# Bidirectional state-space block and routed expert layer with adaptive normalization

A Trainium2 kernel in raw Bass, and a series of changes to it. Each change is traced through the code, then its result is given.

The kernel gives each engine its own instruction stream and orders the streams with counted semaphores. In the first phase the sync engine streams weight chunks through a three-slot `raw` ring. The scalar and vector engines split each projection chunk into `whi` and `wlo`, and the tensor engine projects while the previous group's state-space work runs beside it, with `ybuf` stored to `y_d` by the gpsimd engine and reloaded later by the sync engine. The second phase routes tokens to experts, gathers them into `xgT`, and loops over `nblk` blocks of 64 slots, loading `wg`, `wu` and `wd` per block and computing gate, up and down matmuls in `banks[0]` to `banks[3]`. In that loop `s_ld` announces weights, `s_use` announces finished matmuls, and `s_xe`, `s_gt`, `s_gs`, `s_hd`, `s_oA` and `s_oV` order the scalar and vector steps.

## The inputs

The reference program's inputs, by name, type and shape:

~~~text
x: float32 [1, 256, 2048]
c: float32 [1, 2048]
ctx: float32 [1, 256, 2048]
c_ctx: float32 [2048]
ada_w: float32 [1, 2048, 12288]
ada_b: float32 [1, 12288]
norm_g: float32 [1, 2, 2048]
ssm_w_in: float32 [1, 2048, 10368]
ssm_conv_w: float32 [1, 3, 6144]
ssm_conv_b: float32 [1, 6144]
ssm_a_log: float32 [1, 2, 64]
ssm_dt_bias: float32 [1, 2, 64]
ssm_d: float32 [1, 64]
ssm_norm_g: float32 [1, 4096]
ssm_w_out: float32 [1, 4096, 2048]
win_w_qkv: float32 [0, 2048, 3072]
win_q_g: float32 [0, 128]
win_k_g: float32 [0, 128]
win_sinks: float32 [0, 16]
win_w_out: float32 [0, 2048, 2048]
diff_w_qkv: float32 [0, 2048, 6144]
diff_q_g: float32 [0, 128]
diff_k_g: float32 [0, 128]
diff_lam: float32 [0, 4, 128]
diff_subln_g: float32 [0, 256]
diff_w_out: float32 [0, 2048, 2048]
moe_w_group: float32 [1, 2048, 4]
moe_b_group: float32 [1, 4]
moe_w_expert: float32 [1, 2048, 32]
moe_b_expert: float32 [1, 32]
moe_w_gate: float32 [1, 32, 2048, 512]
moe_w_up: float32 [1, 32, 2048, 512]
moe_w_down: float32 [1, 32, 512, 2048]
~~~

## The kernel

This version passes the check below. Parts that the changes do not touch are left out, as marked.

~~~python
from contextlib import ExitStack
import numpy as np
import concourse.bass as bass
from concourse import mybir
F32 = mybir.dt.float32
F32R = mybir.dt.float32r
I32 = mybir.dt.int32
U32 = mybir.dt.uint32
ALU = mybir.AluOpType
ACT = mybir.ActivationFunctionType
AX_X = mybir.AxisListType.X
P = 128
EPS = 1e-6
NEG = -1.0e30
CHUNKS = [("B", 0), ("C", 0), ("x", 0), ("z", 0), ("z", 1), ("x", 1), ("z", 2), ("z", 3), ("x", 2), ("x", 3)]
NCH = len(CHUNKS)
CONV_AT = {0: 0, 1: 1, 2: 2, 5: 3, 8: 4, 9: 5}
TURN_AT = {0: 0, 2: 1, 5: 2, 8: 3, 9: 4}
NCONV, NTURN = len(CONV_AT), len(TURN_AT)
TURN_BEFORE = {0: -1, 2: 1, 5: 0, 8: 2, 9: 3}
NADA = 8
LOADS = [t for n in range(NADA) for t in (("w", n), ("a", n))] + [("w", 8), ("w", 9)]
RAW = 3
SLOTS = 64
def build(nc, t):
    D = t["x"].shape[2]
    L = t["x"].shape[1]
    LC = t["ctx"].shape[1]
    T = L + LC
    KC = D // P
    TT = L // P
    DI = t["ssm_norm_g"].shape[1]
    IC = DI // P
    HEADS = t["ssm_d"].shape[1]
    CD = t["ssm_conv_w"].shape[2]
    GN = (CD - DI) // 2
    GROUPS = GN // P
    R = HEADS // GROUPS
    GC = IC // GROUPS
    NG, NE, EPG = t["moe_w_group"].shape[2], t["moe_w_expert"].shape[2], t["moe_w_expert"].shape[2] // t["moe_w_group"].shape[2]
    FF = t["moe_w_gate"].shape[3]
    FC = FF // P
    ROWS = 2 * L
    RPAD = ROWS + SLOTS
# ... lines 45 to 47 left out
    PRE = ADA1 + 1
    assert PRE % RAW == 0 and len(LOADS) % RAW == 0
    OUT0 = PRE + len(LOADS) * GROUPS
    M_OUT = 1 + NCH * GROUPS
    HALF = R // 2
    WC = 3 * P
# ... lines 54 to 60 left out
    def w_in_at(g, n):
        kind, c = CHUNKS[n]
        return {"z": Z0 + 512 * g + P * c, "x": X0 + 512 * g + P * c, "B": B0 + P * g, "C": C0 + P * g}[kind]
    def conv_col(g, n):
        kind, c = CHUNKS[n]
        return {"x": GC * g + c, "B": IC + g, "C": IC + GROUPS + g}[kind]
    with ExitStack() as ctx:
        def sb(name, shape, dt=F32):
            return ctx.enter_context(nc.sbuf_tensor(name, shape, dt))
        def sem(name):
            return ctx.enter_context(nc.semaphore(name))
# ... lines 72 to 97 left out
        KB = 1024
        base = (nc.sbuf_base + 63) // 64 * 64
        ARENA = 197 * KB
        arena = ctx.enter_context(nc.sbuf_tensor("arena", [P, (ARENA + 64) // 4], F32))
        def at(name, kb, shape, dt=F32):
            size = int(np.prod(shape[1:])) * 4
            assert kb * KB + size <= ARENA, name
            return nc.alloc_sbuf_tensor_at(name, shape, dt, offset=base + int(kb * KB))
# ... lines 106 to 145 left out
        h2T = at("h2T", 32, [P, KC, L])
        rw = at("rw", 188, [P, KC, NG + NE])
        rbias = at("rbias", 190.5, [P, NG + NE])
        iota_r = at("iota_r", 194, [P, RPAD])
        iota_e = at("iota_e", 51, [P, NE])
        rt = at("rt", 48, [P, TT, 11, NE])
        pick = at("pick", 186, [P, TT, 3, NE])
        rs = at("rs", 184, [P, 12, NE])
        ridx = at("ridx", 187, [P, TT, 2, 8], U32)
        onehot = at("onehot", 32, [P, TT, ROWS])
        wonehot = at("wonehot", 36, [P, TT, ROWS])
        oh_tmp = at("oh_tmp", 40, [P, TT, ROWS])
        outT = at("outT", 16, [P, KC, RPAD])
        xgT = at("xgT", 52, [P, KC, RPAD])
        wg = at("wg", 88, [P, KC, FF])
# ... lines 161 to 172 left out
        banks = [ctx.enter_context(nc.psum_tensor(f"bank{i}", [P, 512], F32)) for i in range(8)]
        TURN, CBK, STK = banks[3], banks[4], [banks[5], banks[4]]
        ADAK = banks[2]
        cum_d = nc.dram_tensor("cum_d", (P, L), F32, kind="Internal").ap()
        y_d = nc.dram_tensor("y_d", (DI, L), F32, kind="Internal").ap()
        mod_d = nc.dram_tensor("mod_d", (ADA2, P), F32, kind="Internal").ap()
# ... lines 179 to 214 left out
        s_dln = sem("s_dln")
        s_cumr = sem("s_cumr")
        s_dw = sem("s_dw")
        s_dec = sem("s_dec")
        s_dtT = sem("s_dtT")
        s_tokm = sem("s_tokm")
        s_bc = sem("s_bc")
        s_cb = sem("s_cb")
        s_cbm = sem("s_cbm")
        s_tg = sem("s_tg")
        s_ct2 = sem("s_ct2")
        s_seg = sem("s_seg")
        s_expw = sem("s_expw")
# ... lines 228 to 283 left out
        GATE, UP, DOWN = 1, 3, 5
# ... lines 285 to 294 left out
        def w_view(ring, slot):
            return ring[:, slot, :].rearrange("p (k n) -> p k n", k=KC)
        def raw_of(pos):
            return pos % RAW
        def raw_count(idx3, pos):
            return 16 * (idx3 + pos // RAW + 1)
        POS = {x: i for i, x in enumerate(LOADS)}
        def group_raw(g):
            return PRE // RAW + (len(LOADS) // RAW) * g
        @block.sync
        def _(sp):
# ... lines 306 to 329 left out
            sp.wait_ge(s_ada, ADA1 - RAW + 1)
            sp.dma_start(w_view(raw, ADA1 % RAW), w_in[:, :, DT0:DT0 + P]).then_inc(s_raw[ADA1 % RAW], 16)
            def slot_free(g, pos, first):
                if pos >= RAW:
                    (kind, n), bg = LOADS[pos - RAW], g
                elif not first:
                    (kind, n), bg = LOADS[pos - RAW + len(LOADS)], g - 1
                elif pos < RAW - 1:
                    sp.wait_ge(s_ada, ADA1 - (RAW - 1) + pos + 1)
                    return
                else:
                    sp.wait_ge(s_lo, 1)
                    return
                if kind == "w":
                    sp.wait_ge(s_lo, NCH * bg + (n + 2))
                else:
                    sp.wait_ge(s_ada, NADA * bg + (ADA1 + n + 1))
            def group_loads(g, first=False):
                for pos, (kind, n) in enumerate(LOADS):
                    slot_free(g, pos, first)
                    if kind == "w" and CHUNKS[n] == ("z", 0):
                        src = w_in[:, :, bass.ds(g * 256 + g * 256, P)]
                    elif kind == "w":
                        src = w_in[:, :, bass.ds(w_in_at(g, n), P)]
                    else:
                        src = ada_w[:, :, bass.ds(P * NADA * g + P * (ADA1 + n), P)]
                    sp.dma_start(w_view(raw, raw_of(pos)), src).then_inc(s_raw[raw_of(pos)], 16)
            group_loads(0, first=True)
            with sp.Fori(1, GROUPS) as g:
                group_loads(g)
            def y_load(g):
                for i in range(2):
                    sp.wait_ge(s_yst[i], 16 * 2 * (g + 1) + 16)
                sp.dma_start(yraw[:, GC * g:GC * g + GC, :],
                             y_d[512 * g:512 * g + 512, :].rearrange("(c p) t -> p c t", p=P)).then_inc(s_yld[g], 16)
            sp.wait_ge(s_win, M_OUT)
            for g in range(GROUPS - 1):
                y_load(g)
            for k in range(IC):
# ... lines 369 to 377 left out
                if k == 2:
                    y_load(GROUPS - 1)
                    sp.wait_ge(s_fin2, IC)
                    sp.dma_start(rw[:, :, 0:NG], t["moe_w_group"][0].rearrange("(k p) n -> p k n", p=P)).then_inc(s_rwl, 16)
                    sp.dma_start(rw[:, :, NG:NG + NE], t["moe_w_expert"][0].rearrange("(k p) n -> p k n", p=P)).then_inc(s_rwl, 16)
                    sp.dma_start(rbias[:, 0:NG], t["moe_b_group"][0].partition_broadcast(P)).then_inc(s_rwl, 16)
                    sp.dma_start(rbias[:, NG:NG + NE], t["moe_b_expert"][0].partition_broadcast(P)).then_inc(s_rwl, 16)
            sp.wait_ge(s_yl, IC)
            sp.dma_start(x1[:, :, :], t["x"][0].rearrange("(t p) d -> p t d", p=P)).then_inc(s_xres, 16)
            sp.wait_ge(s_tab, 1)
            nblk = sp.value_load(itab[0:1, 2 * P:2 * P + 1], min_val=1, max_val=P)
            with sp.Fori(0, nblk) as b:
                e = sp.value_load(itab[0:1, bass.ds(b, 1)], min_val=0, max_val=NE - 1)
                for u, (dst, src, n) in enumerate(((wg, w_gate, KC), (wu, w_up, KC), (wd, w_down, FC))):
                    for hf in range(2):
                        i = 2 * u + hf
                        sp.wait_ge(s_use[i], b + 1)
                        sp.dma_start(dst[:, hf * n // 2:(hf + 1) * n // 2, :],
                                     src[bass.ds(e, 1), :, hf * n // 2:(hf + 1) * n // 2, :].rearrange("o p c n -> (o p) c n")
                                     ).then_inc(s_ld[i], 16)
            for i in range(6):
                sp.wait_ge(s_use[i], nblk + 1)
            sp.dma_start(gate5_b[:, :], mod_d[3 * KC:4 * KC, :].rearrange("a b -> (a b)").partition_broadcast(P)).then_inc(s_g5, 16)
            for q in range(2 * TT * 2):
                tt, nb = q // 4, q % 4
                sp.wait_ge(s_f2, q + 1)
                sp.dma_start(t["out"][0, tt * P:(tt + 1) * P, nb * 512:nb * 512 + 512], fin[:, q % 2, :]).then_inc(s_out[q % 2], 16)
            for i in range(2):
                sp.wait_ge(s_out[i], 16 * TT * 2)
        @block.gpsimd
        def _(pool):
            pool.memset(ident[:, :], 0.0).then_inc(s_const, 1)
            pool.memset(ones[:, :], 1.0).then_inc(s_const, 1)
            pool.iota(pidx[:, :], pattern=[[0, 1]], base=0, channel_multiplier=1,
                      allow_small_or_imprecise_dtypes=True).then_inc(s_const, 1)
            pool.wait_ge(s_const, 3)
            pool.affine_select(out=ident[:, :], in_=ident[:, :], compare_op=ALU.not_equal, fill=1.0, base=0,
                               pattern=[[-1, P]], channel_multiplier=1).then_inc(s_const, 1)
            pool.affine_select(out=tri_up[:, :], in_=ones[:, :], compare_op=ALU.is_ge, fill=0.0, base=0,
                               pattern=[[1, P]], channel_multiplier=-1).then_inc(s_const, 1)
            pool.affine_select(out=tri_lo[:, :], in_=ones[:, :], compare_op=ALU.is_ge, fill=0.0, base=0,
                               pattern=[[-1, P]], channel_multiplier=1).then_inc(s_const, 1)
            pool.affine_select(out=strict[:, :], in_=ones[:, :], compare_op=ALU.is_gt, fill=0.0, base=0,
                               pattern=[[1, P]], channel_multiplier=-1).then_inc(s_strict, 1)
            pool.wait_ge(s_cumr, 1)
            for i in range(2):
                rows = slice(HEADS * i, HEADS * (i + 1))
                pool.dma_start(cum_d[rows, :], dtw[rows, 6, 0:L]).then_inc(s_yst[i], 16)
            for i in range(2):
                pool.wait_ge(s_yst[i], 16)
            def load_bc(s, hf):
                for d in range(2):
                    src = cum_d[bass.ds(R * s + (d * HEADS + HALF * hf), HALF), :].rearrange("a b -> (a b)").partition_broadcast(P)
                    dst = bc[:, d * HALF:(d + 1) * HALF, :].rearrange("p a b -> p (a b)")
                    pool.dma_start(dst, src).then_inc(s_bc, 16)
            def group_io(s):
                pool.wait_ge(s_seg, 2 * s + 1)
                pool.wait_ge(s_ebc, 2 * s + 1)
                load_bc(s, 1)
                for c in range(GC):
                    pool.wait_ge(s_fin2, GC * s + c + 1)
                    pool.dma_start(y_d[bass.ds(512 * s + P * c, P), :], ybuf[:, c % 2, :]).then_inc(s_yst[c % 2], 16)
            load_bc(0, 0)
            with pool.Fori(0, GROUPS - 1) as s:
                group_io(s)
                pool.wait_ge(s_seg, 2 * s + 2)
                pool.wait_ge(s_ebc, 2 * s + 2)
                load_bc(s + 1, 0)
            group_io(GROUPS - 1)
            pool.wait_ge(s_a2r, 1)
            pool.dma_start(mod_d[:, :], a2row[:, :]).then_inc(s_mod, 16)
            pool.wait_ge(s_mod, 16)
            pool.wait_ge(s_fin2, IC)
            for i, dst in enumerate((gate_b, shift_b, scale_b)):
                pool.dma_start(dst[:, :], mod_d[KC * i:KC * i + KC, :].rearrange("a b -> (a b)").partition_broadcast(P)).then_inc(s_modb, 16)
            pool.wait_ge(s_wo, IC)
            pool.iota(iota_r[:, :], pattern=[[1, RPAD]], base=0, channel_multiplier=0,
                      allow_small_or_imprecise_dtypes=True).then_inc(s_iota, 1)
            pool.iota(iota_e[:, :], pattern=[[1, NE]], base=0, channel_multiplier=0,
                      allow_small_or_imprecise_dtypes=True).then_inc(s_iota, 1)
            pool.memset(xgT[:, :, ROWS:RPAD], 0.0).then_inc(s_pad, 1)
        @block.scalar
        def _(act):
            act.wait_ge(s_pk, 1)
            act.activation(cth[:, :, :], cvec[:, :, :], ACT.Tanh).then_inc(s_cth, 1)
            act.wait_ge(s_x, 32)
            for tt in range(4):
                if tt > 0:
                    act.wait_ge(s_ssq, tt)
                act.activation(sqr0[:, :], xrows[:, tt, :], ACT.Square, accum_out=ssq[:, tt:tt + 1]).then_inc(s_ssq, 1)
            act.wait_ge(s_mean, 1)
            act.activation(rms[:, 0:4], ssq[:, 4:8], ACT.Sqrt).then_inc(s_rms, 1)
            act.wait_ge(s_rstd, 1)
            for tt in range(4):
                act.activation(xrows[:, tt, :], xrows[:, tt, :], ACT.Copy, scale=rstd[:, tt:tt + 1]).then_inc(s_xn, 1)
# ... lines 473 to 475 left out
            def conv_hi(g, n):
                m = NCH * g + (n + 1)
                pos = POS[("w", n)]
                act.wait_ge(s_raw[raw_of(pos)], raw_count(group_raw(g), pos))
                if not (isinstance(g, int) and g == 0 and n == 0):
                    act.wait_ge(s_win, m - 1)
                act.activation(whi[:, (n + 1) % 2, :], raw[:, raw_of(pos), :], ACT.Copy).then_inc(s_hi, 1)
            act.wait_ge(s_raw[ADA1 % RAW], 16 * (ADA1 // RAW + 1))
            act.activation(whi[:, 0, :], raw[:, ADA1 % RAW, :], ACT.Copy).then_inc(s_hi, 1)
            conv_hi(0, 0)
            act.wait_ge(s_dtx, 1)
            act.activation(dtw[:, 1, :], dtw[:, 0, :], ACT.Abs).then_inc(s_dabs, 1)
            act.wait_ge(s_dabs, 1)
            act.activation(dtw[:, 1, :], dtw[:, 1, :], ACT.Exp, scale=-1.0).then_inc(s_dexp, 1)
            act.wait_ge(s_pack, 16 * 13)
            act.activation(arate[:, :], alog[:, :], ACT.Exp).then_inc(s_dexp, 1)
            act.wait_ge(s_du, 1)
            act.activation(dtw[:, 3, :], dtw[:, 2, :], ACT.Ln).then_inc(s_dln, 1)
            act.wait_ge(s_cumr, 1)
            act.activation(dtw[:, 7, 0:LC], dtw[:, 6, L:T], ACT.Exp, scale=-1.0, bias=tot[:, 0:1]).then_inc(s_dw, 1)
            def tanh_of(g, n):
                w = T if CHUNKS[n][0] in "Bx" else L
                act.wait_ge(s_drain, NCH * g + (n + 1))
                act.activation(th[:, n % 2, 0:w], cv[:, n % 2, 0:w], ACT.Tanh).then_inc(s_th, 1)
            def turn_store(g, n):
                i = TURN_AT[n]
                act.wait_ge(s_T, NTURN * g + (i + 1))
                if n == 0:
                    act.activation(btok[:, :, :], TURN[:, 0:2 * P].rearrange("p (t n) -> p t n", t=2), ACT.Copy).then_inc(s_Tev, 1)
                else:
                    c = CHUNKS[n][1]
                    act.activation(xtok[:, :, P * c:P * c + P], TURN[:, :].rearrange("p (t n) -> p t n", t=4), ACT.Copy).then_inc(s_Tev, 1)
            def decays(s, hf):
                i = 2 * s + (hf + 1)
                act.wait_ge(s_seg, i)
                act.activation(wts[:, :, :], wts[:, :, :], ACT.Exp).then_inc(s_expw, 1)
                act.wait_ge(s_bc, 32 * i)
                if hf == 1:
                    act.wait_ge(s_y, GC * s + 2)
                act.activation(ce[:, :, :], bc[:, :, :], ACT.Exp).then_inc(s_ebc, 1)
            def steps(g, w, ssd):
                s = g - 1
                for n in range(NCH):
# ... lines 519 to 529 left out
                    if w and n in CONV_AT:
# ... lines 531 to 537 left out
                        act.activation(cv[:, n % 2, 0:width], banks[(n + 1) % 2][:, 0:width], ACT.Identity,
                                       scale=tapc[:, 1, bass.ds(col, 1)], bias=tapc[:, 3, bass.ds(col, 1)]).then_inc(s_cvA, 1)
                    if ssd and n == 0:
                        turn_store(s, 8)
                    if ssd and n == 1:
                        turn_store(s, 9)
                    if ssd and n == 2:
                        act.wait_ge(s_st, s + 1)
                        act.activation(st[:, 0, :], STK[0][:, :], ACT.Copy)
                        act.activation(st[:, 1, :], STK[1][:, :], ACT.Copy).then_inc(s_stev, 1)
                    if w and n in (2, 4, 7):
                        turn_store(g, {2: 0, 4: 2, 7: 5}[n])
# ... lines 550 to 553 left out
            steps(GROUPS, False, True)
            act.wait_ge(s_y, IC)
            for k in range(IC):
                g = k // GC
# ... lines 558 to 564 left out
            for k in range(IC):
# ... lines 566 to 568 left out
                if k >= 2:
                    act.wait_ge(s_wo, k - 1)
                act.activation(whi[:, m % 2, :], raw[:, (OUT0 + k) % RAW, :], ACT.Copy).then_inc(s_hi, 1)
            for tt in range(TT):
                act.wait_ge(s_x1, 4 * (tt + 1))
                act.wait_ge(s_ssq, 4 + tt)
                act.activation(sqr1[:, :], x1[:, tt, :], ACT.Square, accum_out=ssq[:, 2 + tt:3 + tt]).then_inc(s_ssq, 1)
            act.wait_ge(s_mean, 3)
            act.activation(rms[:, 6:8], ssq[:, 4:6], ACT.Sqrt).then_inc(s_rms, 1)
# ... lines 578 to 588 left out
                act.wait_ge(s_xg, k + 1)
                act.activation(xgT[:, k, 0:ROWS], banks[4 + k % 4][:, :], ACT.Copy).then_inc(s_xgA, 1)
            act.wait_ge(s_tab, 1)
            nblk = act.value_load(itab[0:1, 2 * P:2 * P + 1], min_val=1, max_val=P)
            with act.Fori(0, nblk) as b:
                start = act.value_load(itab[0:1, bass.ds(b + P, 1)], min_val=0, max_val=ROWS)
                act.wait_ge(s_use[GATE], b + 2)
                act.activation(gtanh[:, :, :], banks[0][:, 0:FC * SLOTS].rearrange("p (f n) -> p f n", f=FC), ACT.Tanh, scale=0.5).then_inc(s_gt, 1)
                act.wait_ge(s_use[DOWN], b + 2)
                act.activation(outT[:, 0:KC // 2, bass.ds(start, SLOTS)],
                               banks[2][:, :].rearrange("p (c n) -> p c n", c=KC // 2), ACT.Copy).then_inc(s_oA, 1)
            act.wait_ge(s_use[DOWN], nblk + 1)
            for q in range(ROWS // P * 4):
                act.wait_ge(s_fT, q + 1)
                act.activation(ys[:, q // 4, (q % 4) * 512:(q % 4) * 512 + 512], banks[q % 2][:, :], ACT.Copy).then_inc(s_fTe, 1)
        @block.vector
        def _(dve):
            chained = [0]
            def ch(ins):
                chained[0] += 1
                ins.then_inc(s_v, 1)
                dve.wait_ge(s_v, chained[0])
# ... lines 611 to 617 left out
            dve.scalar_tensor_tensor(cvec[:, :, :], cth[:, :, :], 1.0, cvec[:, :, :], ALU.add, ALU.mult).then_inc(s_cvec, 1)
            dve.wait_ge(s_ssq, 4)
            dve.tensor_scalar(ssq[:, 4:8], ssq[:, 0:4], 1.0 / D, EPS, ALU.mult, ALU.add).then_inc(s_mean, 1)
            dve.wait_ge(s_rms, 1)
# ... lines 622 to 640 left out
            def lo(m, slot, raw_tile, free=True):
                dve.wait_ge(s_hi, m + 1)
                if free:
                    dve.wait_ge(s_win, m - 1)
                dve.tensor_tensor(wlo[:, slot, :], raw_tile, whi[:, slot, :].bitcast(F32), ALU.subtract).then_inc(s_lo, 1)
            def conv_lo(g, n):
                lo(NCH * g + (n + 1), (n + 1) % 2, raw[:, raw_of(POS[("w", n)]), :],
                   free=not (isinstance(g, int) and g == 0 and n == 0))
            lo(0, 0, raw[:, ADA1 % RAW, :], free=False)
            conv_lo(0, 0)
            X, E, U, LN, SP_, LA, CUM, WX = range(8)
            dve.wait_ge(s_win, 1)
            dve.wait_ge(s_pack, 16 * 13)
            dve.tensor_scalar(dtw[:, X, :], banks[0][:, :], dtb[:, 0:1], None, ALU.add).then_inc(s_dtx, 1)
            dve.wait_ge(s_dtx, 1)
            dve.wait_ge(s_dexp, 2)
            dve.tensor_scalar(dtw[:, U, :], dtw[:, E, :], 1.0, None, ALU.add).then_inc(s_du, 1)
            dve.wait_ge(s_du, 1)
            ch(dve.tensor_scalar(dtw[:, SP_, :], dtw[:, U, :], 1.0, None, ALU.is_equal))
# ... lines 660 to 672 left out
            dve.tensor_copy(tot[0:64, :], dtw[0:64, CUM, T - 1:T])
            dve.tensor_copy(tot[64:128, :], dtw[64:128, CUM, L:L + 1]).then_inc(s_cumr, 1)
            dve.wait_ge(s_dw, 1)
            dve.tensor_tensor(dtw[:, WX, 0:LC], dtw[:, WX, 0:LC], dtw[:, SP_, L:T], ALU.mult).then_inc(s_dec, 1)
            dve.wait_ge(s_dtT, 1)
            tk = tokm[:, :, :, :].rearrange("p a d h -> p (a d h)")
# ... lines 679 to 700 left out
            def skip_term(g, n):
                c = CHUNKS[n][1]
                dve.wait_ge(s_prod, NCH * g + (n + 1))
                dve.tensor_scalar(dx[:, c, :], slx[:, n % 2, 0:L], dcol[:, bass.ds(GC * g + c, 1)], None, ALU.mult).then_inc(s_dx, 1)
            def differences(s, hf):
                i = 2 * s + (hf + 1)
                dve.wait_ge(s_bc, 32 * i)
                if hf == 1:
                    dve.wait_ge(s_y, GC * s + 2)
                for d in range(2):
                    for r in range(HALF):
                        q = d * HALF + r
                        j0, j1 = (tokg[:, 2 + j, d, HALF * hf + r:HALF * hf + r + 1] for j in range(2))
                        if d == 0:
                            a, b = (0, 2 * P, 0, L), (2 * P, WC, P, L)
                        else:
                            a, b = (0, P, 0, P), (P, WC, 0, L)
                        for (o0, o1, i0, i1), cj in ((a, j0), (b, j1)):
                            last = dve.tensor_scalar(wts[:, q, o0:o1], bc[:, q, i0:i1], cj, 0.0, ALU.subtract, ALU.min)
                last.then_inc(s_seg, 1)
            def weights(s, hf):
                i = 2 * s + (hf + 1)
                dve.wait_ge(s_expw, i)
                dve.wait_ge(s_cbm, s + 1)
                for d in range(2):
                    w = wts[:, d * HALF:(d + 1) * HALF, :]
                    last = dve.tensor_tensor(w, w, cbm[:, d:d + 1, :].broadcast_to([P, HALF, WC]), ALU.mult)
                last.then_inc(s_wts, 1)
                dve.wait_ge(s_ebc, i)
                dve.wait_ge(s_ct2, s + 1)
                dve.tensor_tensor(ce[:, :, :], ce[:, :, :], cT2[:, :].unsqueeze(1).broadcast_to([P, R, L]), ALU.mult).then_inc(s_ce, 1)
            def scaled_x(s):
                dve.wait_ge(s_Tev, NTURN * s + NTURN)
                dve.wait_ge(s_tg, s + 1)
                def by(k, d):
                    return tokg[:, k:k + 2, d, :].unsqueeze(3).broadcast_to([P, 2, R, 64])
                def heads(v):
                    return v.rearrange("p t (r e) -> p t r e", r=R)
                lat, con = heads(xtok[:, 0:2, :]), heads(xtok[:, 2:4, :])
                dve.tensor_tensor(heads(xdtf[:, :, :]), lat, by(0, 0), ALU.mult)
                dve.tensor_tensor(heads(xwf[:, :, :]), con, by(4, 0), ALU.mult)
                dve.tensor_tensor(lat, lat, by(0, 1), ALU.mult)
                dve.tensor_tensor(con, con, by(4, 1), ALU.mult).then_inc(s_xd, 1)
            def finish(s, c):
                dve.wait_ge(s_y, GC * s + (c + 1))
                dve.wait_ge(s_dx, GC * s + (c + 1))
                dve.wait_ge(s_yst[c % 2], 32 * s + (16 * (c // 2) + 16))
                dve.tensor_tensor(ybuf[:, c % 2, :], banks[6 + c % 2][:, 0:L], dx[:, c, :], ALU.add).then_inc(s_fin1, 1)
                dve.wait_ge(s_fin1, GC * s + (c + 1))
                dve.tensor_tensor(ybuf[:, c % 2, :], ybuf[:, c % 2, :], zs[:, c, :], ALU.mult).then_inc(s_fin2, 1)
            def masked(g):
                dve.wait_ge(s_cb, g + 1)
                c0, c1 = CBK[:, 0:L], CBK[:, L:2 * L]
                dve.tensor_tensor(cbm[:, 0, 0:P], c0[:, 0:P], tri_up[:, :], ALU.mult)
                dve.tensor_copy(cbm[:, 0, P:2 * P], c0[:, P:L])
                dve.tensor_tensor(cbm[:, 0, 2 * P:WC], c1[:, P:L], tri_up[:, :], ALU.mult)
                dve.tensor_tensor(cbm[:, 1, 0:P], c0[:, 0:P], tri_lo[:, :], ALU.mult)
                dve.tensor_copy(cbm[:, 1, P:2 * P], c1[:, 0:P])
                dve.tensor_tensor(cbm[:, 1, 2 * P:WC], c1[:, P:L], tri_lo[:, :], ALU.mult).then_inc(s_cbm, 1)
# ... lines 760 to 777 left out
            def steps(g, w, ssd):
                s = g - 1
                for n in range(NCH):
# ... lines 781 to 784 left out
                    if ssd and n == 0:
                        dve.tensor_copy(tokg[:, :, :, :], tokm[:, :, :, bass.ds(R * s, R)]).then_inc(s_tg, 1)
                        dve.wait_ge(s_prod, NCH * s + 2)
                        dve.tensor_copy(cT2[:, :], cT[:, :]).then_inc(s_ct2, 1)
# ... lines 789 to 812 left out
                    if w and n == 9:
                        dve.wait_ge(s_ada, NADA * g + (ADA1 + NADA))
                        dve.tensor_tensor(ada2[:, bass.ds(NADA * g, NADA)], ADAK[:, 128:128 + NADA],
                                          packs[:, 0, bass.ds(NADA * g + ADA1, NADA)], ALU.add).then_inc(s_adaev, 1)
                    if w:
                        drain(g, n)
# ... lines 819 to 839 left out
            for k in range(IC):
# ... lines 841 to 843 left out
                m = M_OUT + k
                dve.wait_ge(s_hi, m + 1)
                if k >= 2:
                    dve.wait_ge(s_wo, k - 1)
# ... lines 848 to 853 left out
            for q in range(8):
# ... lines 855 to 858 left out
                dve.tensor_tensor(x1[:, tt, nb], x1[:, tt, nb], h2[:, tt, nb], ALU.add).then_inc(s_x1, 1)
            dve.wait_ge(s_ssq, 6)
            dve.tensor_scalar(ssq[:, 4:6], ssq[:, 2:4], 1.0 / D, EPS, ALU.mult, ALU.add).then_inc(s_mean, 1)
            dve.wait_ge(s_rms, 3)
# ... lines 863 to 874 left out
            for tt in range(TT):
# ... lines 876 to 895 left out
                for i in range(2):
                    ch(dve.tensor_scalar(pick[:, tt, i, :], iota_e[:, :], rt[:, tt, 6, i:i + 1], None, ALU.is_equal))
                dve.tensor_tensor(pick[:, tt, 2, :], pick[:, tt, 0, :], pick[:, tt, 1, :], ALU.add).then_inc(s_pick, 1)
            CNT, START, NB, BEND, BBEG, OH, OFF, COL, T0 = range(9)
            dve.wait_ge(s_rank, 1)
# ... lines 901 to 917 left out
            ch(dve.tensor_scalar(rs[:, COL, 1:2], rs[:, COL, 1:2], float(ROWS), None, ALU.min))
            dve.tensor_copy(rs[:, COL, 2:3], rs[:, BEND, NE - 1:NE]).then_inc(s_tabc, 1)
            dve.wait_ge(s_tabr, 1)
            dve.tensor_copy(itab[0:1, :], banks[3][0:1, 0:3 * P]).then_inc(s_tab, 1)
# ... lines 922 to 950 left out
            start0 = dve.value_load(itab[0:1, P:P + 1], min_val=0, max_val=ROWS)
            dve.tensor_copy(xe[:, :, :], xgT[:, :, bass.ds(start0, SLOTS)]).then_inc(s_xe, 1)
            with dve.Fori(0, nblk) as b:
                start = dve.value_load(itab[0:1, bass.ds(b + P, 1)], min_val=0, max_val=ROWS)
                after = dve.value_load(itab[0:1, bass.ds(b + (P + 1), 1)], min_val=0, max_val=ROWS)
                dve.wait_ge(s_gt, b + 1)
                dve.scalar_tensor_tensor(gsil[:, :, :].rearrange("p f n -> p (f n)"), gtanh[:, :, :].rearrange("p f n -> p (f n)"), 1.0,
                                         banks[0][:, 0:FC * SLOTS], ALU.add, ALU.mult).then_inc(s_gs, 1)
                dve.wait_ge(s_use[UP], b + 2)
                dve.wait_ge(s_gs, b + 1)
                dve.scalar_tensor_tensor(hdn[:, :, :].rearrange("p f n -> p (f n)"), gsil[:, :, :].rearrange("p f n -> p (f n)"), 0.5,
                                         banks[1][:, 0:FC * SLOTS], ALU.mult, ALU.mult).then_inc(s_hd, 1)
                dve.tensor_copy(xe[:, :, :], xgT[:, :, bass.ds(after, SLOTS)]).then_inc(s_xe, 1)
                dve.wait_ge(s_use[DOWN], b + 2)
                dve.tensor_copy(outT[:, KC // 2:KC, bass.ds(start, SLOTS)],
                                banks[3][:, :].rearrange("p (c n) -> p c n", c=KC // 2)).then_inc(s_oV, 1)
            dve.wait_ge(s_g5, 16)
            for q in range(8):
                tt, nb = q // 4, slice(q % 4 * 512, q % 4 * 512 + 512)
                dve.wait_ge(s_fy, q + 1)
# ... lines 971 to 976 left out
        def _(pe):
# ... lines 978 to 997 left out
            def project(bank, slot, width, inc, k_wait=None):
                wh, wl = w_view(whi, slot), w_view(wlo, slot)
                for k in range(KC):
                    if k_wait:
                        pe.wait_ge(s_hl, k + 1)
                    pe.matmul(bank[:, 0:width], wh[:, k, :], hTh[:, k, 0:width], start=(k == 0), stop=False)
                    pe.matmul(bank[:, 0:width], wh[:, k, :], hTl[:, k, 0:width], start=False, stop=False)
                    last = pe.matmul(bank[:, 0:width], wl[:, k, :], hTh[:, k, 0:width], start=False, stop=(k == KC - 1))
                last.then_inc(inc, 1)
# ... lines 1007 to 1015 left out
            def turn(g, n):
                i = NTURN * g + TURN_AT[n]
                pe.wait_ge(s_prod, NCH * g + (n + 1))
                if not (isinstance(g, int) and g == 0 and n == 0):
                    pe.wait_ge(s_Tev, i)
                if n == 0:
                    tiles = [(0, L), (1, L + P)]
                else:
                    tiles = [(q, P * q) for q in range(4)]
                for q, a in tiles:
                    last = pe.transpose(TURN[:, P * q:P * q + P], slx[:, n % 2, a:a + P], ident[:, :])
                last.then_inc(s_T, 1)
            def states(s):
                pe.wait_ge(s_xd, s + 1)
                pe.wait_ge(s_cbm, s + 1)
                for d in range(2):
                    for j in range(2):
                        rhs = xwf[:, j, :] if d == 0 else xtok[:, 2 + j, :]
                        last = pe.matmul(STK[d][:, :], btok[:, j, :], rhs, start=(j == 0), stop=(j == 1))
                last.then_inc(s_st, 1)
            def y_chunk(s, c):
                hf = c // 2
                pe.wait_ge(s_wts, 2 * s + (hf + 1))
                pe.wait_ge(s_ce, 2 * s + (hf + 1))
                pe.wait_ge(s_stev, s + 1)
                if c >= 2:
                    pe.wait_ge(s_fin1, GC * s + (c - 1))
                for r in (2 * c, 2 * c + 1):
                    o = banks[6 + c % 2][64 * (r % 2):64 * (r % 2) + 64, 0:L]
                    hs = slice(64 * r, 64 * r + 64)
                    for d in range(2):
# ... lines 1047 to 1051 left out
                        else:
                            pe.matmul(o[:, 0:P], xtok[:, 0, hs], wts[:, q, 0:P], start=False, stop=False)
                            last = pe.matmul(o, xtok[:, 1, hs], wts[:, q, P:WC], start=False, stop=True)
                last.then_inc(s_y, 1)
            def c_times_b(g):
                pe.wait_ge(s_bT, g + 1)
                pe.wait_ge(s_prod, NCH * g + 2)
                if not (isinstance(g, int) and g == 0):
                    pe.wait_ge(s_stev, g)
                for j in range(2):
                    last = pe.matmul(CBK[:, L * j:L * j + L], bT[:, P * j:P * j + P], cT[:, :], start=True, stop=True)
                last.then_inc(s_cb, 1)
            def steps(g, w, ssd):
                s = g - 1
                for n in range(NCH):
                    if w:
                        m = NCH * g + (n + 1)
                        pe.wait_ge(s_hi, m + 1)
                        pe.wait_ge(s_lo, m + 1)
                        if isinstance(g, int) and g == 0 and n == 0:
# ... lines 1072 to 1105 left out
            pe.wait_ge(s_adaev, GROUPS)
            pe.wait_ge(s_stev, GROUPS)
            for k in range(IC):
                pe.wait_ge(s_ysq, k + 1)
# ... lines 1110 to 1128 left out
            for k in range(KC):
                if k >= 2:
                    pe.wait_ge(s_h2tV if k % 2 == 0 else s_h2tA, k // 2)
                for tt in range(TT):
                    last = pe.transpose(banks[k % 2][:, P * tt:P * tt + P], h2[:, tt, P * k:P * k + P], ident[:, :])
# ... lines 1134 to 1146 left out
            pe.matmul(banks[2][:, 2 * NE:3 * NE], ones[:, :], pick[:, 0, 2, :], start=True, stop=False)
            pe.matmul(banks[2][:, 2 * NE:3 * NE], strict[:, :], pick[:, 1, 2, :], start=False, stop=True).then_inc(s_rank, 1)
            pe.wait_ge(s_tabc, 1)
            for i in range(3):
# ... lines 1151 to 1153 left out
            for k in range(KC):
                if k >= 4:
                    pe.wait_ge(s_xgV if k % 2 == 0 else s_xgA, (k - 4) // 2 + 1)
                for tt in range(TT):
                    last = pe.matmul(banks[4 + k % 4][:, :], h2[:, tt, k:D:KC], onehot[:, tt, :], start=(tt == 0), stop=(tt == TT - 1))
# ... lines 1159 to 1162 left out
                    for tt in range(TT):
                        last = pe.transpose(banks[q][:, 256 * i + P * tt:256 * i + P * tt + P],
                                            wonehot[:, tt, P * (2 * q + i):P * (2 * q + i) + P], ident[:, :])
                last.then_inc(s_gTp, 1)
            pe.wait_ge(s_gTv, 2)
            pe.wait_ge(s_tab, 1)
            for i in range(6):
                pe.sem_inc(s_use[i], 1)
            nblk = pe.value_load(itab[0:1, 2 * P:2 * P + 1], min_val=1, max_val=P)
            with pe.Fori(0, nblk) as b:
                for u, (w, bank) in enumerate(((wg, banks[0]), (wu, banks[1]))):
                    if u == 0:
                        pe.wait_ge(s_xe, b + 1)
                    for hf in range(2):
                        pe.wait_ge(s_ld[2 * u + hf], b * 16 + 16)
                        for f in range(FC):
                            for k in range(hf * KC // 2, (hf + 1) * KC // 2):
                                last = pe.matmul(bank[:, SLOTS * f:SLOTS * f + SLOTS], w[:, k, P * f:P * f + P], xe[:, k, :],
                                                 start=(hf == 0 and f == 0 and k == 0), stop=(k == KC - 1), skip_group_check=True)
                        last.then_inc(s_use[2 * u + hf], 1)
                pe.wait_ge(s_hd, b + 1)
                for hf in range(2):
                    pe.wait_ge(s_ld[4 + hf], b * 16 + 16)
                    for f in range(hf * FC // 2, (hf + 1) * FC // 2):
                        for c in range(KC):
                            last = pe.matmul(banks[2 + c // 8][:, SLOTS * (c % 8):SLOTS * (c % 8) + SLOTS], wd[:, f, P * c:P * c + P],
                                             hdn[:, f, :], start=(f == 0 and c % 8 == 0), stop=(f == FC - 1), skip_group_check=True)
                    last.then_inc(s_use[4 + hf], 1)
            pe.wait_ge(s_oA, nblk)
            pe.wait_ge(s_oV, nblk)
            for q in range(4 * ROWS // P):
                if q >= 2:
# ... lines 1195 to 1207 left out
_USED = ["x", "c", "ctx", "c_ctx", "ada_w", "ada_b", "norm_g", "ssm_w_in", "ssm_conv_w", "ssm_conv_b", "ssm_a_log",
         "ssm_dt_bias", "ssm_d", "ssm_norm_g", "ssm_w_out", "moe_w_group", "moe_b_group", "moe_w_expert", "moe_b_expert",
         "moe_w_gate", "moe_w_up", "moe_w_down"]
def kernel(**inputs):
# ... lines 1212 to 1217 left out
    for name in _USED:
        a = _np.ascontiguousarray(inputs[name])
        arrays[f"in_{name}"] = a
        t[name] = nc.dram_tensor(f"in_{name}", a.shape, _mybir.dt.from_np(a.dtype), kind="ExternalInput").ap()
    shape = _np.shape(inputs["x"])
    t["out"] = nc.dram_tensor("out_0", shape, _mybir.dt.float32, kind="ExternalOutput").ap()
# ... lines 1224 to 1227 left out
~~~

## The check

Each version is built for the chip and then run in the instruction-level simulator with its race detector on. The run must end, and the outputs must be finite and agree with the reference within bounds. A version can fail by a data race (a PSUM bank conflict among them), a semaphore race, a deadlock, NaN or inf, wrong values, a read of memory that it has not written, or a refusal by the build. The simulator fills memory that was never written with NaN and refuses most reads of bytes that still belong to an earlier tile.

## Change 1, to the kernel above

~~~diff
--- before.py
+++ after.py
@@ -1173,6 +1173,9 @@
                 for u, (w, bank) in enumerate(((wg, banks[0]), (wu, banks[1]))):
                     if u == 0:
                         pe.wait_ge(s_xe, b + 1)
+                        pe.wait_ge(s_gs, b)
+                    else:
+                        pe.wait_ge(s_hd, b)
                     for hf in range(2):
                         pe.wait_ge(s_ld[2 * u + hf], b * 16 + 16)
                         for f in range(FC):
@@ -1181,6 +1184,8 @@
                                                  start=(hf == 0 and f == 0 and k == 0), stop=(k == KC - 1), skip_group_check=True)
                         last.then_inc(s_use[2 * u + hf], 1)
                 pe.wait_ge(s_hd, b + 1)
+                pe.wait_ge(s_oA, b)
+                pe.wait_ge(s_oV, b)
                 for hf in range(2):
                     pe.wait_ge(s_ld[4 + hf], b * 16 + 16)
                     for f in range(hf * FC // 2, (hf + 1) * FC // 2):
~~~

The change adds waits on `s_gs`, `s_hd`, `s_oA` and `s_oV` to the tensor engine's block loop, ahead of the gate, up and down matmuls. Two things are to be checked: whether each count of `b` is reached without needing work that the tensor engine issues after that wait, and whether the counts cover every earlier read of `banks[0]` to `banks[3]` before it is overwritten.

In trip `b` the tensor engine issues gate, up and down matmuls in that order, and each new wait asks for `b` increments, one per earlier block. `s_gs` of block `b - 1` follows the tanh that raises `s_gt`, and that tanh waits on `s_use[GATE]`. With the start value 1 from `pe.sem_inc(s_use[i], 1)`, its count stands for block `b - 1`'s own gate matmuls. In the same way `s_hd` needs that block's up matmuls, and `s_oA` and `s_oV` need its down matmuls. All of these stand earlier on the tensor queue, so no circle forms, and at trip 0 every count is 0.

`banks[0]` is read into `gtanh` and then into `gsil`; the second read waits for `s_gt` and raises `s_gs`, so `s_gs` covers both. `banks[1]` is read into `hdn` under `s_hd`, `banks[2]` by the scalar copy under `s_oA`, and `banks[3]` by the vector copy under `s_oV`. An increment attached to an engine instruction fires on its completion. Block `b` therefore overwrites each bank after block `b - 1` has read it.

Verdict: it passes the check.

Result: the version passed the check.

## Change 2, on top of change 1

This one passes the check and is taken as given; some later changes start from it.

~~~diff
--- before.py
+++ after.py
@@ -218,6 +218,7 @@
         s_dec = sem("s_dec")
         s_dtT = sem("s_dtT")
         s_tokm = sem("s_tokm")
+        s_cum = sem("s_cum")
         s_bc = sem("s_bc")
         s_cb = sem("s_cb")
         s_cbm = sem("s_cbm")
@@ -359,7 +360,7 @@
                 group_loads(g)
             def y_load(g):
                 for i in range(2):
-                    sp.wait_ge(s_yst[i], 16 * 2 * (g + 1) + 16)
+                    sp.wait_ge(s_yst[i], 16 * 2 * (g + 1))
                 sp.dma_start(yraw[:, GC * g:GC * g + GC, :],
                              y_d[512 * g:512 * g + 512, :].rearrange("(c p) t -> p c t", p=P)).then_inc(s_yld[g], 16)
             sp.wait_ge(s_win, M_OUT)
@@ -391,12 +392,12 @@
                 for u, (dst, src, n) in enumerate(((wg, w_gate, KC), (wu, w_up, KC), (wd, w_down, FC))):
                     for hf in range(2):
                         i = 2 * u + hf
-                        sp.wait_ge(s_use[i], b + 1)
+                        sp.wait_ge(s_use[i], b)
                         sp.dma_start(dst[:, hf * n // 2:(hf + 1) * n // 2, :],
                                      src[bass.ds(e, 1), :, hf * n // 2:(hf + 1) * n // 2, :].rearrange("o p c n -> (o p) c n")
                                      ).then_inc(s_ld[i], 16)
             for i in range(6):
-                sp.wait_ge(s_use[i], nblk + 1)
+                sp.wait_ge(s_use[i], nblk)
             sp.dma_start(gate5_b[:, :], mod_d[3 * KC:4 * KC, :].rearrange("a b -> (a b)").partition_broadcast(P)).then_inc(s_g5, 16)
             for q in range(2 * TT * 2):
                 tt, nb = q // 4, q % 4
@@ -420,11 +421,8 @@
             pool.affine_select(out=strict[:, :], in_=ones[:, :], compare_op=ALU.is_gt, fill=0.0, base=0,
                                pattern=[[1, P]], channel_multiplier=-1).then_inc(s_strict, 1)
             pool.wait_ge(s_cumr, 1)
-            for i in range(2):
-                rows = slice(HEADS * i, HEADS * (i + 1))
-                pool.dma_start(cum_d[rows, :], dtw[rows, 6, 0:L]).then_inc(s_yst[i], 16)
-            for i in range(2):
-                pool.wait_ge(s_yst[i], 16)
+            pool.dma_start(cum_d[:, :], dtw[:, 6, 0:L]).then_inc(s_cum, 16)
+            pool.wait_ge(s_cum, 16)
             def load_bc(s, hf):
                 for d in range(2):
                     src = cum_d[bass.ds(R * s + (d * HEADS + HALF * hf), HALF), :].rearrange("a b -> (a b)").partition_broadcast(P)
@@ -592,12 +590,13 @@
             nblk = act.value_load(itab[0:1, 2 * P:2 * P + 1], min_val=1, max_val=P)
             with act.Fori(0, nblk) as b:
                 start = act.value_load(itab[0:1, bass.ds(b + P, 1)], min_val=0, max_val=ROWS)
-                act.wait_ge(s_use[GATE], b + 2)
+                act.wait_ge(s_use[GATE], b + 1)
+                act.wait_ge(s_gs, b)
                 act.activation(gtanh[:, :, :], banks[0][:, 0:FC * SLOTS].rearrange("p (f n) -> p f n", f=FC), ACT.Tanh, scale=0.5).then_inc(s_gt, 1)
-                act.wait_ge(s_use[DOWN], b + 2)
+                act.wait_ge(s_use[DOWN], b + 1)
                 act.activation(outT[:, 0:KC // 2, bass.ds(start, SLOTS)],
                                banks[2][:, :].rearrange("p (c n) -> p c n", c=KC // 2), ACT.Copy).then_inc(s_oA, 1)
-            act.wait_ge(s_use[DOWN], nblk + 1)
+            act.wait_ge(s_use[5], nblk)
             for q in range(ROWS // P * 4):
                 act.wait_ge(s_fT, q + 1)
                 act.activation(ys[:, q // 4, (q % 4) * 512:(q % 4) * 512 + 512], banks[q % 2][:, :], ACT.Copy).then_inc(s_fTe, 1)
@@ -744,7 +743,8 @@
             def finish(s, c):
                 dve.wait_ge(s_y, GC * s + (c + 1))
                 dve.wait_ge(s_dx, GC * s + (c + 1))
-                dve.wait_ge(s_yst[c % 2], 32 * s + (16 * (c // 2) + 16))
+                if not (isinstance(s, int) and s == 0 and c < 2):
+                    dve.wait_ge(s_yst[c % 2], 32 * s + 16 * (c // 2))
                 dve.tensor_tensor(ybuf[:, c % 2, :], banks[6 + c % 2][:, 0:L], dx[:, c, :], ALU.add).then_inc(s_fin1, 1)
                 dve.wait_ge(s_fin1, GC * s + (c + 1))
                 dve.tensor_tensor(ybuf[:, c % 2, :], ybuf[:, c % 2, :], zs[:, c, :], ALU.mult).then_inc(s_fin2, 1)
@@ -956,12 +956,12 @@
                 dve.wait_ge(s_gt, b + 1)
                 dve.scalar_tensor_tensor(gsil[:, :, :].rearrange("p f n -> p (f n)"), gtanh[:, :, :].rearrange("p f n -> p (f n)"), 1.0,
                                          banks[0][:, 0:FC * SLOTS], ALU.add, ALU.mult).then_inc(s_gs, 1)
-                dve.wait_ge(s_use[UP], b + 2)
+                dve.wait_ge(s_use[UP], b + 1)
                 dve.wait_ge(s_gs, b + 1)
                 dve.scalar_tensor_tensor(hdn[:, :, :].rearrange("p f n -> p (f n)"), gsil[:, :, :].rearrange("p f n -> p (f n)"), 0.5,
                                          banks[1][:, 0:FC * SLOTS], ALU.mult, ALU.mult).then_inc(s_hd, 1)
                 dve.tensor_copy(xe[:, :, :], xgT[:, :, bass.ds(after, SLOTS)]).then_inc(s_xe, 1)
-                dve.wait_ge(s_use[DOWN], b + 2)
+                dve.wait_ge(s_use[DOWN], b + 1)
                 dve.tensor_copy(outT[:, KC // 2:KC, bass.ds(start, SLOTS)],
                                 banks[3][:, :].rearrange("p (c n) -> p c n", c=KC // 2)).then_inc(s_oV, 1)
             dve.wait_ge(s_g5, 16)
@@ -1027,6 +1027,8 @@
                 last.then_inc(s_T, 1)
             def states(s):
                 pe.wait_ge(s_xd, s + 1)
+                if not (isinstance(s, int) and s == 0):
+                    pe.wait_ge(s_stev, s)
                 pe.wait_ge(s_cbm, s + 1)
                 for d in range(2):
                     for j in range(2):
@@ -1166,8 +1168,6 @@
                 last.then_inc(s_gTp, 1)
             pe.wait_ge(s_gTv, 2)
             pe.wait_ge(s_tab, 1)
-            for i in range(6):
-                pe.sem_inc(s_use[i], 1)
             nblk = pe.value_load(itab[0:1, 2 * P:2 * P + 1], min_val=1, max_val=P)
             with pe.Fori(0, nblk) as b:
                 for u, (w, bank) in enumerate(((wg, banks[0]), (wu, banks[1]))):
~~~

## Change 3, on top of change 2

~~~diff
--- before.py
+++ after.py
@@ -460,8 +460,6 @@
             act.activation(cth[:, :, :], cvec[:, :, :], ACT.Tanh).then_inc(s_cth, 1)
             act.wait_ge(s_x, 32)
             for tt in range(4):
-                if tt > 0:
-                    act.wait_ge(s_ssq, tt)
                 act.activation(sqr0[:, :], xrows[:, tt, :], ACT.Square, accum_out=ssq[:, tt:tt + 1]).then_inc(s_ssq, 1)
             act.wait_ge(s_mean, 1)
             act.activation(rms[:, 0:4], ssq[:, 4:8], ACT.Sqrt).then_inc(s_rms, 1)
@@ -704,7 +702,10 @@
             def differences(s, hf):
                 i = 2 * s + (hf + 1)
                 dve.wait_ge(s_bc, 32 * i)
-                if hf == 1:
+                if hf == 0:
+                    if not (isinstance(s, int) and s == 0):
+                        dve.wait_ge(s_y, GC * s)
+                else:
                     dve.wait_ge(s_y, GC * s + 2)
                 for d in range(2):
                     for r in range(HALF):
~~~

The change drops the `s_ssq` wait between the first four `Square` activations and adds an `s_y` wait to the first half of `differences`. Two things are to be checked: whether successive writes of `sqr0` by the scalar engine are ordered without that wait, and whether `s_y` can reach `GC * s` before `differences(s, 0)` needs it.

The loop issues four `Square` activations, each with `sqr0[:, :]` as output and its own `ssq` column as `accum_out`. In the version it starts from, activation `tt` waits for `s_ssq` at `tt`, so the previous write has completed. Now `act.wait_ge(s_x, 32)` stands before the loop and nothing stands between the four. The ScalarE page of the Trainium skill says that back-to-back ACTIVATEs overlap by about 93 ns, so issue order does not show that activation 0 is done when activation 1 starts. Activation 1 writes the same `sqr0` bytes with no semaphore wait after the first write, and the race detector meets this at `tt` = 1. On a chip the values carried on are the separate `ssq` columns, read behind `s_ssq` at 4, so it is the detector's rule that is broken.

The wait in `differences(s, 0)` follows `s_bc` at 32 * (2s + 1). The gpsimd engine issues that `load_bc` after `group_io(s - 1)`, which waited for `s_fin2` at 4s, and the last of those `finish` calls waited for `s_y` at 4s. This second place holds.

Verdict: it fails with a data race.

Result: the version failed with a data race.

~~~text
RaceCondition: Single-core race (core 0)
WRITE(sqr0_75) without proper synchronization with prior op WRITE(sqr0_75) which is Activation instruction #2, but this WRITE is only synchronized with Activation instructions through #0.
Prior Instruction I-713 : ACT Activation wait:S[s_x]>=32 out=[dt.float32@sqr0_75_set:[[2048, 128], [1, 2048]], dt.float32@ssq_set:[[8, 128], [1, 1]]] in=[dt.float32@xrows_72_set:[[8192, 128], [1, 2048]], 0, 1, 0] func=ActivationFunctionType.Square  update:S[s_ssq]++1
Current Instruction I-714 : ACT Activation out=[dt.float32@sqr0_75_set:[[2048, 128], [1, 2048]], dt.float32@ssq_set+1:[[8, 128], [1, 1]]] in=[dt.float32@xrows_72_set+2048:[[8192, 128], [1, 2048]], 0, 1, 0] func=ActivationFunctionType.Square  update:S[s_ssq]++1
~~~

## Change 4, to the kernel above

~~~diff
--- before.py
+++ after.py
@@ -592,12 +592,13 @@
             nblk = act.value_load(itab[0:1, 2 * P:2 * P + 1], min_val=1, max_val=P)
             with act.Fori(0, nblk) as b:
                 start = act.value_load(itab[0:1, bass.ds(b + P, 1)], min_val=0, max_val=ROWS)
-                act.wait_ge(s_use[GATE], b + 2)
+                act.wait_ge(s_use[GATE], b + 1)
+                act.wait_ge(s_gs, b)
                 act.activation(gtanh[:, :, :], banks[0][:, 0:FC * SLOTS].rearrange("p (f n) -> p f n", f=FC), ACT.Tanh, scale=0.5).then_inc(s_gt, 1)
-                act.wait_ge(s_use[DOWN], b + 2)
+                act.wait_ge(s_use[DOWN], b + 1)
                 act.activation(outT[:, 0:KC // 2, bass.ds(start, SLOTS)],
                                banks[2][:, :].rearrange("p (c n) -> p c n", c=KC // 2), ACT.Copy).then_inc(s_oA, 1)
-            act.wait_ge(s_use[DOWN], nblk + 1)
+            act.wait_ge(s_use[5], nblk)
             for q in range(ROWS // P * 4):
                 act.wait_ge(s_fT, q + 1)
                 act.activation(ys[:, q // 4, (q % 4) * 512:(q % 4) * 512 + 512], banks[q % 2][:, :], ACT.Copy).then_inc(s_fTe, 1)
@@ -705,7 +706,10 @@
             def differences(s, hf):
                 i = 2 * s + (hf + 1)
                 dve.wait_ge(s_bc, 32 * i)
-                if hf == 1:
+                if hf == 0:
+                    if not (isinstance(s, int) and s == 0):
+                        dve.wait_ge(s_y, GC * s)
+                else:
                     dve.wait_ge(s_y, GC * s + 2)
                 for d in range(2):
                     for r in range(HALF):
@@ -744,7 +748,8 @@
             def finish(s, c):
                 dve.wait_ge(s_y, GC * s + (c + 1))
                 dve.wait_ge(s_dx, GC * s + (c + 1))
-                dve.wait_ge(s_yst[c % 2], 32 * s + (16 * (c // 2) + 16))
+                if not (isinstance(s, int) and s == 0 and c < 2):
+                    dve.wait_ge(s_yst[c % 2], 32 * s + 16 * (c // 2))
                 dve.tensor_tensor(ybuf[:, c % 2, :], banks[6 + c % 2][:, 0:L], dx[:, c, :], ALU.add).then_inc(s_fin1, 1)
                 dve.wait_ge(s_fin1, GC * s + (c + 1))
                 dve.tensor_tensor(ybuf[:, c % 2, :], ybuf[:, c % 2, :], zs[:, c, :], ALU.mult).then_inc(s_fin2, 1)
~~~

The change lowers the scalar engine's `s_use` counts and the `s_yst` counts in `finish`, and adds waits on `s_gs` and, in `differences`, on `s_y`. Two things are to be checked: whether `s_use[GATE]` and `s_use[DOWN]` at `b + 1` imply that block `b`'s matmuls have completed, and whether the `s_yst` counts in `finish` imply that the earlier store from `ybuf` has landed.

`pe.sem_inc(s_use[i], 1)` still puts 1 into each `s_use[i]`, so block `b`'s gate and down matmuls bring `s_use[GATE]` and `s_use[DOWN]` to `b + 2`. At `b + 1` only the blocks up to `b - 1` are sure to be done, and at `b = 0` none, so the scalar engine would read `banks[0]` and `banks[2]` too soon. That fault waits its turn: the block loop stands behind `act.wait_ge(s_y, IC)`, and the last `y_chunk` call needs `s_fin1` at 30, which includes the third `finish` of group 0.

The `cum_d` stores also still add 16 to each `s_yst[i]`, and the gpsimd engine waits for both. `finish(0, 0)` fills `ybuf[:, 0, :]`, and its store to `y_d` raises `s_yst[0]` from 16 to 32 when it lands. `finish(0, 2)` writes the same slot, since 2 % 2 = 0, and waits for 32 * 0 + 16 * 1 = 16. The `cum_d` store has supplied that already. The waits on `s_y` and `s_dx` at 3 concern the tensor and vector engines, so the vector engine's write races with the DMA still reading `ybuf`.

Verdict: it fails with a data race.

Result: the version failed with a data race.

~~~text
RaceCondition: Single-core race (core 0)
WRITE(ybuf_71) without proper synchronization with prior op READ(ybuf_71) that updates s_yst0 to 32, but this WRITE only waited on s_yst0 >= 16. The prior op is SDMA packets on SWDGE queue 0 (qPoolDynamic) engines 0,1,2,3,4,5,6,7,8,9,10,11,12,13,14,15 (#6 on engine 0).
Prior Instruction I-638 :  PL DMACopy out=[dt.float32@y_d_set:R[Pool_tmp_636][[256, 128], [1, 256]], R64[Pool_bcreg1_lo:Pool_bcreg1_hi]] in=[dt.float32@ybuf_71_set:[[512, 128], [1, 256]], R64[Pool_bcreg1_lo:Pool_bcreg1_hi]] queue=qPoolDynamic mode=Copy oob_is_err=True cce_op=AluOpType.bypass single_packet=False ant_dge_precooked=False  update:S[s_yst0]+=16
[cut]
~~~

## Change 5, on top of change 2

~~~diff
--- before.py
+++ after.py
@@ -704,7 +704,10 @@
             def differences(s, hf):
                 i = 2 * s + (hf + 1)
                 dve.wait_ge(s_bc, 32 * i)
-                if hf == 1:
+                if hf == 0:
+                    if not (isinstance(s, int) and s == 0):
+                        dve.wait_ge(s_y, GC * s)
+                else:
                     dve.wait_ge(s_y, GC * s + 2)
                 for d in range(2):
                     for r in range(HALF):
@@ -1173,9 +1176,6 @@
                 for u, (w, bank) in enumerate(((wg, banks[0]), (wu, banks[1]))):
                     if u == 0:
                         pe.wait_ge(s_xe, b + 1)
-                        pe.wait_ge(s_gs, b)
-                    else:
-                        pe.wait_ge(s_hd, b)
                     for hf in range(2):
                         pe.wait_ge(s_ld[2 * u + hf], b * 16 + 16)
                         for f in range(FC):
@@ -1184,8 +1184,6 @@
                                                  start=(hf == 0 and f == 0 and k == 0), stop=(k == KC - 1), skip_group_check=True)
                         last.then_inc(s_use[2 * u + hf], 1)
                 pe.wait_ge(s_hd, b + 1)
-                pe.wait_ge(s_oA, b)
-                pe.wait_ge(s_oV, b)
                 for hf in range(2):
                     pe.wait_ge(s_ld[4 + hf], b * 16 + 16)
                     for f in range(hf * FC // 2, (hf + 1) * FC // 2):
~~~

The change removes the tensor engine's waits on `s_gs`, `s_hd` at `b`, `s_oA` and `s_oV` from the block loop and adds an `s_y` wait to `differences`. Two things are to be checked: whether `s_xe` at `b + 1` orders earlier reads of `banks[0]` and `banks[1]` before their overwrite, and whether `s_hd` at `b + 1` does so for `banks[2]` and `banks[3]`.

`s_xe` is raised once before the vector loop and once per block, after the write of `hdn`, so `b + 1` stands for block `b - 1`'s copy into `xe`. On the vector queue the `gsil` and `hdn` instructions precede that copy. A semaphore confirms it: block `b - 1`'s down matmuls waited for `s_hd` at `b`. That `hdn` waited for `s_gs` at `b`, and its `gsil` for `s_gt` at `b`. Both reads of `banks[0]` and the read of `banks[1]` are therefore complete.

In block `b - 1` the scalar copy out of `banks[2]` precedes the tanh of block `b`, and the vector copy out of `banks[3]` precedes the `gsil` of block `b`. The PSUM page of the Trainium skill calls both queues strict FIFO, and the first kernel, which passes, relies on the same order: its tensor loop lacks the same four waits. That tanh's `s_gt` releases `gsil`, whose `s_gs` releases `hdn`, so `s_hd` at `b + 1` follows both copies. At trip 0 the removed counts were 0.

In `differences`, `s_bc` at 32 * (2s + 1) already follows `s_fin2` at 4s, and `finish` had waited for `s_y` at 4s, so the added wait blocks nothing.

Verdict: it passes the check.

Result: the version passed the check.

## Change 6, on top of change 2

~~~diff
--- before.py
+++ after.py
@@ -704,7 +704,10 @@
             def differences(s, hf):
                 i = 2 * s + (hf + 1)
                 dve.wait_ge(s_bc, 32 * i)
-                if hf == 1:
+                if hf == 0:
+                    if not (isinstance(s, int) and s == 0):
+                        dve.wait_ge(s_y, GC * s)
+                else:
                     dve.wait_ge(s_y, GC * s + 2)
                 for d in range(2):
                     for r in range(HALF):
~~~

The change makes `differences` wait in its first half, except for a literal `s` of 0, until `s_y` reaches `GC * s`. Two things are to be checked: whether the tensor engine can bring `s_y` to `GC * s` without work that the vector engine issues after this wait, and whether that count covers every read of `wts` by the previous group's `y_chunk` calls.

Each group has `GC` = 4 chunks, so for group `s` the new count is 4s. The line before it, `dve.wait_ge(s_bc, 32 * i)`, has i = 2s + 1 and is met when `load_bc(s, 0)` has landed. For `s` above 0 the gpsimd engine issues that load after `group_io(s - 1)`, which waits for `s_fin2` up to 4(s - 1) + 4 = 4s. The `finish` that supplies that last increment itself waited for `s_y` at 4s. Once `s_bc` lets the vector engine pass, `s_y` is already there, so the wait needs nothing that the vector engine issues later. A register `s` of 0 asks for 0.

`y_chunk` reads `wts` in its matmuls and attaches one `s_y` increment to the last. Chunks 0 and 1 use the first half and chunks 2 and 3 the second, so 4s counts all four chunks of group `s - 1`. The TensorE page of the Trainium skill says that matmuls complete in program order, so an increment on the last one covers those before it. `differences(s, 0)` overwrites `wts` after all these reads.

Verdict: it passes the check.

Result: the version passed the check.
